# A change to a kernel

A Trainium2 kernel in raw Bass. Each change is traced through the code before it is run; then its result is given, and at the end why.

## The inputs

From the reference program:

~~~python
D_MODEL = 1024
BATCH = 1
SEQ = 1024
DEPTH = 1
DEC_BATCH = 8
DEC_SEQ = 4
PAST_LEN = 8192
PAGE_SIZE = 128
CONV_WIDTH = D_MODEL
CONV_K = 3
GDN_HEADS = 8
GDN_DK = 128
GDN_DV = 128
GDN_CONV_K = 4
GDN_CHUNK = 64
GDN_QK = GDN_HEADS * GDN_DK
GDN_V = GDN_HEADS * GDN_DV
GDN_CONV_CH = 2 * GDN_QK + GDN_V
MEM_TOKENS = 256
MEM_HEADS = 4
MEM_HEAD_DIM = D_MODEL // MEM_HEADS
MEM_Q = MEM_HEADS * MEM_HEAD_DIM
PEER_HEADS = 8
PEER_N_KEYS = 128
PEER_N_EXPERTS = PEER_N_KEYS * PEER_N_KEYS
PEER_D_KEY = 256
PEER_D_HALF = PEER_D_KEY // 2
PEER_TOPK = 16
PEER_BLOCK = 256
N_BRANCHES = 3
EPS = 1e-6
SPLITS = (CONV_WIDTH, CONV_WIDTH, CONV_WIDTH,
          GDN_QK, GDN_QK, GDN_V, GDN_V, GDN_HEADS, GDN_HEADS,
          MEM_Q, N_BRANCHES * D_MODEL)
IN_COLS = 3 * CONV_WIDTH + 2 * GDN_QK + 2 * GDN_V + 2 * GDN_HEADS + MEM_Q + N_BRANCHES * D_MODEL
kernel_name = 'hybrid_conv_gdn_mem_peer_step'
~~~

The reference program's inputs, by name, type and shape:

~~~text
x_prompt: float32 [1, 1024, 1024]
x_sample: float32 [8, 4, 1024]
mem_prompt: float32 [1, 256, 1024]
cache_mem_k: float32 [1, 8, 256, 4, 256]
cache_mem_v: float32 [1, 8, 256, 4, 256]
state_conv: float32 [1, 8, 2, 1024]
state_gdn_conv: float32 [1, 8, 3, 3072]
state_gdn: float32 [1, 8, 8, 128, 128]
norm_mix_g: float32 [1, 1024]
w_in: float32 [1, 1024, 11280]
conv_w: float32 [1, 3, 1024]
gdn_conv_w: float32 [1, 4, 3072]
gdn_a_log: float32 [1, 8]
gdn_dt_bias: float32 [1, 8]
gdn_norm_g: float32 [1, 128]
mem_norm_g: float32 [1, 1024]
w_mem_kv: float32 [1, 1024, 2048]
w_br_conv: float32 [1, 1024, 1024]
w_br_gdn: float32 [1, 1024, 1024]
w_br_mem: float32 [1, 1024, 1024]
w_out: float32 [1, 1024, 1024]
norm_ffn_g: float32 [1, 1024]
peer_w_q: float32 [1, 1024, 2048]
peer_sub_keys: float32 [1, 2, 8, 128, 128]
peer_u: float32 [1, 16384, 1024]
peer_v: float32 [1, 16384, 1024]
final_norm_g: float32 [1024]
~~~

## The kernel

This version passes the check below. Parts that the changes do not touch are left out, as marked.

~~~python
from contextlib import ExitStack
import concourse.bass as bass
from concourse import mybir
P = 128
F32 = mybir.dt.float32
F32R = mybir.dt.float32r
I32 = mybir.dt.int32
U32 = mybir.dt.uint32
ALU = mybir.AluOpType
ACT = mybir.ActivationFunctionType
X = mybir.AxisListType.X
ds = bass.ds
D = 1024
KT = D // P
TP = 1024
NB, TS = 8, 4
NS = NB * TS
N = TP + NS
NCH = 3
CH = N // NCH
NT = 9
CK, GK = 3, 4
H = 8
M = 256
MT = M // P
MH = 4
TOPK = 16
# ... lines 28 to 33 left out
A_GAIN = A_TAP + CK
A_ROWS = A_GAIN + 4
MIX, FFN, FINAL, MEM = range(4)
G_TAP = NB * (GK - 1)
G_ROWS = G_TAP + GK
A_OUT = (NB + 1) * (CK - 1)
G_OUT = (NB + 1) * (GK - 1)
def chunk(c):
    return slice(c * CH, (c + 1) * CH)
class Weights:
    def __init__(self, nc, ctx, name, slots_of=None):
        def sem(n):
            return nc.alloc_semaphore(f"{name}_{n}")
# ... lines 47 to 57 left out
        self.high = [ctx.enter_context(nc.sbuf_tensor(f"{name}_high{s}", [P, KT, P], F32R)) for s in range(2)]
        self.low = [ctx.enter_context(nc.sbuf_tensor(f"{name}_low{s}", [P, KT, P], F32R)) for s in range(2)]
def load_weights(sp, wt, dram, column, w, s, first=False):
# ... lines 61 to 65 left out
def cut_weights(pool, wt, s, turn, w, first=False):
# ... lines 67 to 74 left out
def multiply(pe, wt, high, low, banks, s, rows=P, cut=None):
# ... lines 76 to 86 left out
    def __init__(self, eng, sem, base=0):
        self.eng, self.sem, self.base, self.n = eng, sem, base, 0
# ... lines 89 to 110 left out
        def sb(name, shape):
            return ctx.enter_context(nc.sbuf_tensor("su_" + name, shape, F32))
        def sem(name):
            return nc.alloc_semaphore("su_" + name)
# ... lines 115 to 120 left out
        sq = sb("sq", [P, 3, CH])
        root, rinv = sb("root", [P, CH]), sb("rinv", [P, CH])
        full = sb("full", [P, 4, CH])
        ps_t = ctx.enter_context(nc.psum_tensor("su_t", [P, 3, 512], F32))
# ... lines 125 to 130 left out
        turned, mem_kept, x_kept, x_saved = sem("turned"), sem("mem_kept"), sem("x_kept"), sem("x_saved")
        squared, summed, rooted, inverted = sem("squared"), sem("summed"), sem("rooted"), sem("inverted")
# ... lines 133 to 135 left out
        block = ctx.enter_context(nc.Block())
# ... lines 137 to 224 left out
            def turn(kind, t):
                arrive(kind, t)
                size = P if kind == "mem" else x_size[t]
                for half in range(2):
                    q = 2 * t + half + (0 if kind == "mem" else 2 * MT)
                    bank_free(q)
                    for c in range(4):
                        at = (4 * half + c) * P
                        last = pe.transpose(ps_t[:, q % 3, c * P:c * P + size], slot(kind, t)[0:size, at:at + P],
                                            k["ident"][0:size, 0:size])
                    last.then_inc(turned, 1)
# ... lines 236 to 456 left out
    starts, total = {}, 0
    for name, tiles, _ in RUNS:
# ... lines 459 to 463 left out
        def sb(name, shape, dt=F32):
            return ctx.enter_context(nc.sbuf_tensor(name, shape, dt))
        def sem(name):
            return nc.alloc_semaphore(name)
        ps = ctx.enter_context(nc.psum_tensor("p_in", [P, 2, 4, 512], F32))
# ... lines 469 to 485 left out
        stored = [sem("stored0"), sem("stored1")]
# ... lines 487 to 489 left out
        block = ctx.enter_context(nc.Block())
# ... lines 491 to 506 left out
        def _(pool):
            with pool.Fori(1, total // 2) as i:
                for u in range(2):
                    cut_weights(pool, wt, u, i, 2 * i + u)
# ... lines 511 to 692 left out
SCALE = (D // MH) ** -0.5
# ... lines 694 to 698 left out
        def sb(name, shape, dt=F32):
            return ctx.enter_context(nc.sbuf_tensor(name, shape, dt))
        def sem(name):
            return nc.alloc_semaphore("ap_" + name)
        q = sb("ap_q", [P, 2, KT, P])
        probs = sb("ap_probs", [P, 2, MH, M])
        top, bias, total, inv = (sb("ap_" + n, [P, 2, MH]) for n in ("top", "bias", "total", "inv"))
# ... lines 706 to 708 left out
        ps_t = ctx.enter_context(nc.psum_tensor("ap_t", [P, MH * MT, P], F32))
        ps_o = ctx.enter_context(nc.psum_tensor("ap_o_ps", [P, KT, P], F32))
        landed = [sem("landed0"), sem("landed1")]
        stored = [sem("stored0"), sem("stored1")]
        scored, topped, biased, raised, own, normed, turned, kept, summed, out_kept = (
            sem(n) for n in ("scored", "topped", "biased", "raised", "own", "normed", "turned", "kept", "summed", "out_kept"))
        block = ctx.enter_context(nc.Block())
        @block.sync
        def _(sp):
            def load(t, s, first=False):
                if not first:
                    sp.wait_ge(scored, t - 1)
                sp.dma_start(q[:, s, :, :], tmp["mq"][:, :, ds(t * P, P)]).then_inc(landed[s], 16)
            for s in range(2):
                load(s, s, first=True)
            for b in range(NB):
                load_cache(sp, io, cache, cache_in, "cache_mem_k", b)
            with sp.Fori(1, tiles // 2) as i:
                for s in range(2):
                    load(2 * i + s, s)
        @block.gpsimd
        def _(pool):
            with pool.Fori(0, tiles // 2) as i:
                for s in range(2):
                    pool.wait_ge(out_kept, 2 * i + s + 1)
                    pool.dma_start(tmp["ym"][:, :, ds((2 * i + s) * P, P)], o[:, s, :, :]).then_inc(stored[s], 16)
            for s in range(2):
                pool.wait_ge(stored[s], 16 * (tiles // 2))
# ... lines 737 to 748 left out
            def values(i, s):
                t = 2 * i + s
                pe.wait_ge(normed, t + 1)
                for b in range(MH * MT):
                    last = pe.transpose(ps_t[:, b, :], probs[:, s, b // MT, (b % MT) * P:(b % MT + 1) * P], k["ident"][:, :])
                last.then_inc(turned, 1)
                pe.wait_ge(kept, t + 1)
                for c in range(KT):
                    for m in range(MT):
                        last = pe.matmul(ps_o[:, c, :], v_rows[:, m, c * P:(c + 1) * P], pT[:, s, (c // 2) * MT + m, :],
                                         start=(m == 0), stop=(m == MT - 1))
                last.then_inc(summed, 1)
# ... lines 761 to 807 left out
            def turn(i, kind=None):
                for s in range(2):
                    t = 2 * i + s
                    dve.wait_ge(scored, t + 1)
                    dve.reduce_max(top[:, s, :], ps_s[:, :, :], X).then_inc(topped, 1)
                    norm(t, s)
                    if s == 1:
                        outputs(i, t - 1, 0, first=(kind == "first"))
                    elif kind != "first":
                        outputs(i - 1, t - 1, 1, first=(kind == "second"))
# ... lines 818 to 822 left out
def attend_samples(nc, k, io, tmp, cache, cache_in):
    R = MH * TS
    with ExitStack() as ctx:
        def sb(name, shape, dt=F32):
            return ctx.enter_context(nc.sbuf_tensor(name, shape, dt))
        def sem(name):
            return nc.alloc_semaphore("as_" + name)
# ... lines 830 to 833 left out
        top, bias, total, inv = (sb("as_" + n, [P, 1]) for n in ("top", "bias", "total", "inv"))
        pT = sb("as_pT", [P, MT, P])
        o = sb("as_o", [P, KT, NS])
        ps_t = ctx.enter_context(nc.psum_tensor("as_t", [P, 4, 4, P], F32))
        ps_s = ctx.enter_context(nc.psum_tensor("as_s", [P, 512], F32))
        ps_o = ctx.enter_context(nc.psum_tensor("as_o_ps", [P, KT, NS], F32))
        q_in, zeroed, padded, turned, kept, kept_act, scored, summed, out_kept, stored = (
            sem(n) for n in ("q_in", "zeroed", "padded", "turned", "kept", "kept_act", "scored", "summed", "out_kept", "stored"))
        soft = sem("soft")
        block = ctx.enter_context(nc.Block())
        @block.sync
        def _(sp):
            sp.dma_start(q[:, :, :], tmp["mq"][:, :, TP:N]).then_inc(q_in, 16)
            for b in range(NB):
                sp.wait_ge(turned, 4 * (b + 1))
                load_cache(sp, io, cache, cache_in, "cache_mem_v", b)
            sp.wait_ge(out_kept, 1)
            sp.dma_start(tmp["ym"][:, :, TP:N], o[:, :, :]).then_inc(stored, 16)
            sp.wait_ge(stored, 16)
# ... lines 853 to 879 left out
        def _(act):
            for g in range(0, 4 * NB, 2):
                act.wait_ge(turned, g + 1)
                if g >= 8:
                    act.wait_ge(scored, g // 4 - 1)
                act.copy(kT[:, (g // 4) % 2, 4 * (g % 2):4 * (g % 2) + 4, (g // 2 % 2) * P:(g // 2 % 2 + 1) * P],
                         ps_t[:, g % 4, :, :]).then_inc(kept_act, 1)
            act.wait_ge(soft, 1)
            act.mul(bias[:, :], top[:, :], -SCALE).then_inc(soft, 1)
            act.wait_ge(soft, 2)
            act.activation(probs[:, :], ps_s[:, 0:M], ACT.Exp, bias=bias[:, 0:1], scale=SCALE,
                           accum_out=total[:, 0:1]).then_inc(soft, 1)
        @block.tensor
        def _(pe):
            def turn(b):
                pe.wait_ge(cache_in[b], 16)
                for g in range(4 * b, 4 * b + 4):
                    if g >= 4:
                        pe.wait_ge(kept if g % 2 else kept_act, (g - 4) // 2 + 1)
                    for c in range(4):
                        at = (4 * (g % 2) + c) * P
                        last = pe.transpose(ps_t[:, g % 4, c, :], cache[:, b, g // 2 % 2, at:at + P], k["ident"][:, :])
                    last.then_inc(turned, 1)
# ... lines 903 to 928 left out
HG = H // 2
# ... lines 930 to 932 left out
def over_columns(values, columns=P):
    return values.unsqueeze(2).broadcast_to([values.shape[0], values.shape[1], columns])
def decay_sums(nc, k):
    with ExitStack() as ctx:
        def sem(name):
            return nc.alloc_semaphore("sums_" + name)
        ps = ctx.enter_context(nc.psum_tensor("sums_ps", [P, 3, NT * H], F32))
        summed, masked, done = sem("summed"), sem("masked"), sem("done")
        block = ctx.enter_context(nc.Block())
        @block.tensor
        def _(pe):
            for n, mask in enumerate(("upto", "after", "ones")):
                last = pe.matmul(ps[:, n, :], k[mask][:, :], k["glog"][:, :, :], start=True, stop=True)
            last.then_inc(summed, 1)
        @block.scalar
        def _(act):
            act.wait_ge(summed, 1)
            act.activation(k["decays"][:, :, :, :], ps[:, :, :], ACT.Exp).then_inc(done, 1)
        @block.vector
        def _(dve):
            dve.wait_ge(done, 1)
            dve.tensor_tensor(k["beta_decay"][:, :, :], k["beta"][:, :, :], k["decays"][:, 0, :, :], ALU.mult)
# ... lines 955 to 967 left out
def delta_prompt(nc, k, io, tmp, S_seq, S_seq_in):
    chunks = TP // P
    NL = len(LEVELS)
    with ExitStack() as ctx:
        def sb(name, dt=F32):
            return [ctx.enter_context(nc.sbuf_tensor(f"dp_{name}{g}", [P, HG, P], dt)) for g in range(2)]
        def sem(name):
            return nc.alloc_semaphore("dp_" + name)
# ... lines 976 to 987 left out
        banks = ctx.enter_context(nc.psum_tensor("dp_ps", [P, 2, 4, HG, P], F32))
        landed = [sem("landed0"), sem("landed1")]
        stored = [sem("stored0"), sem("stored1")]
# ... lines 991 to 995 left out
        block = ctx.enter_context(nc.Block())
# ... lines 997 to 1043 left out
            def turn(out, src):
                for h in range(HG):
                    last = pe.transpose(out[:, h, :], src[:, h, :], k["ident"][:, :])
                return last
# ... lines 1048 to 1143 left out
        def _(act):
# ... lines 1145 to 1151 left out
            def root(n, g, summed, rooted, out):
# ... lines 1153 to 1214 left out
                    own.did(pool.tensor_tensor(weight[g][:, :, :], over_heads(k["after"][:, :]), over_columns(beta), ALU.mult))
# ... lines 1216 to 1235 left out
        def _(dve):
# ... lines 1237 to 1267 left out
            def chunk_turn(i, s, kind=None):
# ... lines 1269 to 1283 left out
                    dve.tensor_tensor(inv[g][:, :, :], over_heads(k["ident"][:, :]), Lm[g][:, 0, :, :], ALU.subtract)
                    dve.wait_ge(m["turned1"], n + 1)
                    dve.tensor_tensor(invT[g][:, :, :], over_heads(k["ident"][:, :]), B(g, 2), ALU.subtract).then_inc(m["inv_ready"], 1)
# ... lines 1287 to 1289 left out
                for lv in range(1, NL):
                    for g in range(2):
                        n = 2 * t + g
                        dve.wait_ge(m["grown"], level_at(t, lv - 1, g, NL - 1))
                        if lv < NL - 1:
                            at = blocks_of(inv[g], lv, 0)
                            dve.tensor_tensor(at, at, packed(B(g, 0), lv), ALU.subtract)
                        at = blocks_of(invT[g], lv, 1)
# ... lines 1298 to 1342 left out
def delta_samples(nc, k, io, tmp, S, S_in):
    levels = [s for s in LEVELS if s < TS]
    last_tile = NT - 1
    with ExitStack() as ctx:
        def sb(name, shape, dt=F32):
            return ctx.enter_context(nc.sbuf_tensor("ds_" + name, shape, dt))
        def sem(name):
            return nc.alloc_semaphore("ds_" + name)
        qkv = sb("qkv", [P, 3, H, NS])
        z = sb("z", [P, H, NS])
        upto, after = sb("upto", [NS, NS]), sb("after", [NS, NS])
        sq, root, rinv = sb("sq", [P, 2, H, NS]), sb("root", [P, 2, H, NS]), sb("rinv", [P, 2, H, NS])
# ... lines 1355 to 1358 left out
        sums, beta_decay = sb("sums", [NS, 2, H]), sb("beta_decay", [NS, H])
# ... lines 1360 to 1370 left out
        ps = ctx.enter_context(nc.psum_tensor("ds_ps", [P, 8, 512], F32))
        landed, made, did_pe, did_act, stored, S_step = (
# ... lines 1373 to 1376 left out
        block = ctx.enter_context(nc.Block())
        def cols(b, rows=P, n=NS):
            return ps[0:rows, b, 0:H * n].rearrange("p (h n) -> p h n", n=n)
        def wide(b, rows=NS):
# ... lines 1381 to 1383 left out
        def _(sp):
            sp.dma_start(qkv[:, :, :, :], tmp["qkv"][:, :, TP:N].rearrange("p (a h) n -> p a h n", h=H)).then_inc(landed, 16)
            sp.dma_start(z[:, :, :], tmp["z"][:, :, TP:N]).then_inc(landed, 16)
            sp.wait_ge(made, 21)
            sp.dma_start(tmp["yb"][:, :, TP:N], y[:, :, :]).then_inc(stored, 16)
            for h in range(H):
                sp.wait_ge(S_step, 2 * h + 2)
                sp.dma_start(io["out_gdn_s"][:, h].rearrange("b d e -> d b e"), S[:, :, h, :]).then_inc(stored, 16)
            sp.wait_ge(stored, 16 * (H + 1))
# ... lines 1393 to 1410 left out
            own.did(dve.tensor_tensor(after[:, :], k["after"][0:NS, 0:NS], k["same_seq"][:, :], ALU.mult))
# ... lines 1412 to 1434 left out
            dve.tensor_tensor(inv[:, :, :], over_heads(k["ident"][0:NS, 0:NS], H), Lm[:, 0, :, :], ALU.subtract)
            dve.wait_ge(did_pe, 4)
            own.did(dve.tensor_tensor(invT[:, :, :], over_heads(k["ident"][0:NS, 0:NS], H), cols(6, NS), ALU.subtract))
# ... lines 1438 to 1502 left out
            def turn(out, src, n):
                for h in range(H):
                    last = pe.transpose(out[:, h, :], src[:, h, :], k["ident"][0:n, 0:n])
                return last
# ... lines 1507 to 1551 left out
def multiply_by_rows(pe, wt, high, low, banks, s, cut=None, row_done=None):
# ... lines 1553 to 1564 left out
def merge_branches(nc, k, io, tmp, x2T, high, low, wt, wt_next, gain):
    stages = (("ya", "w_br_conv"), ("yb", "w_br_gdn"), ("ym", "w_br_mem"))
    W0 = 3 * KT
    units = NCH * KT
    with ExitStack() as ctx:
        def sb(name, shape, dt=F32):
            return ctx.enter_context(nc.sbuf_tensor("mb_" + name, shape, dt))
        def sem(name):
            return nc.alloc_semaphore("mb_" + name)
        ps = ctx.enter_context(nc.psum_tensor("mb_ps", [P, 2, 4, 512], F32))
        raw = sb("raw", [P, KT, N])
        gate = sb("gate", [P, 2, N])
# ... lines 1577 to 1581 left out
        root, rinv = gate[:, 0, chunk(0)], gate[:, 0, chunk(1)]
        sq = [gate[:, 1, chunk(n)] for n in range(NCH)]
# ... lines 1584 to 1591 left out
        squared, summed, rooted, inverted, normed, h_high_made, h_low_made, x2_out = (
            sem(n) for n in ("squared", "summed", "rooted", "inverted", "normed", "h_high_made", "h_low_made", "x2_out"))
        block = ctx.enter_context(nc.Block())
# ... lines 1595 to 1647 left out
        def _(pe):
# ... lines 1649 to 1672 left out
            def rows(u, kks, cut=False):
# ... lines 1674 to 1775 left out
        def _(dve):
# ... lines 1777 to 1781 left out
            def weigh(st, i, s):
# ... lines 1783 to 1786 left out
                for n in range(NCH):
                    at = merged[:, ds(c, 1), chunk(n)].rearrange("p o n -> p (o n)") if st == 0 else part[:, s, chunk(n)]
# ... lines 1789 to 1793 left out
            def weigh_last():
# ... lines 1795 to 1797 left out
                for n in range(NCH):
                    dve.tensor_tensor(part[:, 1, chunk(n)], ps[:, 1, n, 0:CH], gate[:, 1, chunk(n)], ALU.mult).then_inc(weighed, 1)
                    dve.wait_ge(weighed, n + 1)
                    at = merged[:, KT - 1, chunk(n)]
# ... lines 1802 to 1810 left out
            def scale(n, cs):
# ... lines 1812 to 1857 left out
ROUTE_TILES = 2 * H + 4
SPREAD_TILES = 44
STASHED = ROUTE_TILES + SPREAD_TILES
# ... lines 1861 to 1864 left out
class Acts:
    def __init__(self, nc, ctx):
        def sb(name, shape, dt=F32):
            return ctx.enter_context(nc.sbuf_tensor("ea_" + name, shape, dt))
        def sem(name):
            return nc.alloc_semaphore("ea_" + name)
        self.u_raw = sb("u_raw", [P, 2, D])
        self.uT_high = [sb(f"uT_high{s}", [P, KT, P], F32R) for s in range(2)]
        self.uT_low = [sb(f"uT_low{s}", [P, KT, P], F32R) for s in range(2)]
        self.coef = sb("coef", [P, 2, N])
        self.ps_t = ctx.enter_context(nc.psum_tensor("ea_t", [P, 2, 4, P], F32))
        self.banks = ctx.enter_context(nc.psum_tensor("ea_banks", [P, NCH, 512], F32))
        self.u_in = [sem("u_in0"), sem("u_in1")]
        self.u_turned, self.uT_high_made, self.uT_low_made = sem("u_turned"), sem("uT_high_made"), sem("uT_low_made")
        self.chunk_done, self.chunk_kept = sem("chunk_done"), sem("chunk_kept")
        self.stored = [sem("stored0"), sem("stored1")]
def load_u(eng, acts, io, e, s):
    eng.dma_start(acts.u_raw[:, s, :], io["peer_u"][ds(e * P, P), :]).then_inc(acts.u_in[s], 16)
def turn_u(pe, k, acts, half, s, first=False):
# ... lines 1884 to 1888 left out
        last = pe.transpose(acts.ps_t[:, c // 4, c % 4, :], acts.u_raw[:, s, c * P:(c + 1) * P], k["ident"][:, :])
# ... lines 1890 to 1900 left out
def raise_u(act, acts, io, e, s, before, more=True):
# ... lines 1902 to 1907 left out
        last = act.copy(acts.uT_high[s][:, 4 * b:4 * b + 4, :], acts.ps_t[:, b, :, :])
    last.then_inc(acts.uT_high_made, 1)
def gelu_chunk(act, acts, tmp, half, s, n, q, first=False):
# ... lines 1911 to 1914 left out
    if n == NCH - 1:
        act.wait_ge(acts.chunk_kept, q + 1)
        act.dma_start(tmp["acts"][ds(2 * half + s, 1), :, :].rearrange("o p n -> p (o n)"), acts.coef[:, s, :]).then_inc(acts.stored[s], 16)
def cut_u(dve, acts, e, s):
    dve.wait_ge(acts.uT_high_made, e + 1)
    for b in range(2):
        last = dve.tensor_tensor(acts.uT_low[s][:, 4 * b:4 * b + 4, :], acts.ps_t[:, b, :, :],
                                 acts.uT_high[s][:, 4 * b:4 * b + 4, :].bitcast(F32), ALU.subtract)
    last.then_inc(acts.uT_low_made, 1)
def acts_end(e):
    return 6 * e + 6 if e < 2 * H else 12 * H + 3 * (e - 2 * H) + 3
def top_experts(nc, k, io, tmp, high, low, room, picks, wt, acts):
# ... lines 1927 to 1929 left out
    with ExitStack() as ctx:
        def sb(name, shape, dt=F32):
            return ctx.enter_context(nc.sbuf_tensor("tk_" + name, shape, dt))
        def sem(name):
            return nc.alloc_semaphore("tk_" + name)
        ps = ctx.enter_context(nc.psum_tensor("tk_ps", [P, 3, 512], F32))
# ... lines 1936 to 1941 left out
        rows = free[:, 3 * NT * P:6 * NT * P].rearrange("q (t n c) -> q t n c", t=NT, n=3)
        cand = free[:, 6 * NT * P:6 * NT * P + NT * PAIRS].rearrange("q (t c) -> q t c", t=NT)
        top = [sb(f"top{s}", [P, NT, TOPK]) for s in range(2)]
        at = [sb(f"at{s}", [P, NT, TOPK], U32) for s in range(2)]
        keys_in = [sem("keys_in0"), sem("keys_in1")]
        turned, keysT_kept, padded = sem("turned"), sem("keysT_kept"), sem("padded")
# ... lines 1948 to 1950 left out
        sums = sb("sums", [P, NT, TOPK])
# ... lines 1952 to 1957 left out
        shifted, total, inv = sb("shifted", [P, NT, TOPK]), sb("total", [P, NT]), sb("inv", [P, NT])
# ... lines 1959 to 1961 left out
        block = ctx.enter_context(nc.Block())
        @block.sync
        def _(sp):
            for s in range(2):
                load_u(sp, acts, io, s, s)
            for w in range(tiles):
                if w >= 2:
                    sp.wait_ge(turned, w - 1)
                sp.dma_start(keys[:, w % 2, :], io["peer_sub_keys"][w % 2, w // 2]).then_inc(keys_in[w % 2], 16)
            with sp.Fori(1, tiles // 2) as i:
                for u in range(2):
                    load_weights(sp, wt, io["peer_w_q"], (2 * i + u) * P, 2 * i + u, u)
# ... lines 1974 to 1989 left out
        def _(pool):
            for s in range(2):
                pool.memset(qT[s][:, N:NT * P], 0.0).then_inc(padded, 1)
            cut_queries(pool, 1, 0)
            with pool.Fori(1, H - 1) as i:
                cut_queries(pool, i, 1)
                cut_queries(pool, i + 1, 0)
                pick_keys(pool, i - 1)
            cut_queries(pool, H - 1, 1)
            pick_keys(pool, H - 2)
            pick_keys(pool, H - 1)
# ... lines 2001 to 2003 left out
        def _(pe):
            def product(i, u, first=False):
                w, q = 2 * i + u, 12 * i + 6 * u
                pe.wait_ge(wt.low_made, w + 1)
                for n in range(NCH):
                    if not first:
                        pe.wait_ge(acts.chunk_kept, q + n - 2)
# ... lines 2011 to 2016 left out
            def scores(i, u, first=False):
                w = 2 * i + u
                pe.wait_ge(acts.chunk_kept, 12 * i + 6 * u + 3)
# ... lines 2020 to 2032 left out
            for w in range(tiles):
# ... lines 2034 to 2036 left out
                pe.transpose(ps[:, w % 2, 0:P], keys[:, w % 2, :], k["ident"][:, :]).then_inc(turned, 1)
# ... lines 2038 to 2064 left out
        def _(act):
# ... lines 2066 to 2072 left out
            def keep_q(i, u):
                for n in range(NCH):
                    act.wait_ge(acts.chunk_done, 12 * i + 6 * u + n + 1)
                    act.copy(qT[u][:, chunk(n)], acts.banks[:, n, 0:CH]).then_inc(acts.chunk_kept, 1)
# ... lines 2077 to 2116 left out
        def _(dve):
            cut_u(dve, acts, 0, 0)
            for w in range(tiles):
                dve.wait_ge(turned, w + 1)
# ... lines 2121 to 2150 left out
            def select(h, own):
                for a0, a1, nb, at0 in ((0, TOP_A, TOPK, 0), (TOP_A, TOPK, TOP_B, WIDE)):
                    one = top[0][:, :, a0:a1].unsqueeze(3).broadcast_to([P, NT, a1 - a0, nb])
                    two = top[1][:, :, 0:nb].unsqueeze(2).broadcast_to([P, NT, a1 - a0, nb])
                    pairs = cand[:, :, at0:at0 + (a1 - a0) * nb].rearrange("p t (a b) -> p t a b", b=nb)
# ... lines 2156 to 2175 left out
                dve.tensor_tensor(shifted[:, :, :], sums[:, :, :], over_columns(sums[:, :, 0], TOPK), ALU.subtract).then_inc(shifted_done, 1)
# ... lines 2177 to 2244 left out
def spread_gates(nc, k, io, tmp, high, low, room, picks, wt, acts):
    UN = 4
    BT = GATE_BLOCK
    blocks = N // BT
    units = 2 * BT // UN
    per_tile = units // 4
    SLOTS = 3
    with ExitStack() as ctx:
        def sb(name, shape, dt=F32):
            return ctx.enter_context(nc.sbuf_tensor("sg_" + name, shape, dt))
        def sem(name):
            return nc.alloc_semaphore("sg_" + name)
# ... lines 2257 to 2263 left out
        ps = ctx.enter_context(nc.psum_tensor("sg_ps", [P, SLOTS, UN, P], F32))
        cut, now_made, hot_made, spread, kept = (sem(n) for n in ("cut", "now_made", "hot_made", "spread", "kept"))
        stored = [sem("stored0"), sem("stored1")]
# ... lines 2267 to 2272 left out
        def _(dve):
# ... lines 2274 to 2277 left out
            def round_of(i, first=False):
                if not first:
                    dve.wait_ge(hot_made, units * i)
                dve.tensor_copy(now, chosen[:, :, ds(i * 2 * BT, 2 * BT)]).then_inc(now_made, 1)
                dve.wait_ge(now_made, i + 1)
                for r in range(units):
                    s = r % SLOTS
                    if not (first and r < SLOTS):
                        dve.wait_ge(spread, units * i + r - (SLOTS - 1))
                    for u in range(UN):
                        at = r * UN + u
# ... lines 2289 to 2301 left out
        def _(pe):
            def unit(i, r, first=False):
                s = r % SLOTS
                pe.wait_ge(hot_made, units * i + r + 1)
                if not (first and r < SLOTS):
                    pe.wait_ge(kept, units * i + r - (SLOTS - 1))
# ... lines 2308 to 2325 left out
        def _(act):
            def keep(i, r):
                act.wait_ge(spread, units * i + r + 1)
                at = r * UN % BT
                act.copy(out[r * UN // BT][:, :, at:at + UN], ps[:, r % SLOTS, :, :].rearrange("p n i -> p i n")).then_inc(kept, 1)
            def round_of(i, first=False):
                for r in range(units):
                    if r * UN % BT == 0 and not first:
                        act.wait_ge(stored[r * UN // BT], 16 * i)
# ... lines 2335 to 2345 left out
            for s in range(2):
                act.wait_ge(acts.stored[s], 16 * (STASHED // 2))
        @block.sync
        def _(sp):
            with sp.Fori(0, rounds) as i:
                for bs in range(2):
                    sp.wait_ge(kept, units * i + (bs + 1) * units // 2)
                    sp.dma_start(tmp["gates"][ds(2 * i + bs, 1), :, :, :].rearrange("o j i n -> j (o i) n"), out[bs]).then_inc(stored[bs], 16)
            for bs in range(2):
                sp.wait_ge(stored[bs], 16 * rounds)
def experts(nc, k, io, tmp, high, low, yT, acts, wt):
    pairs = STASHED // 2
    assert 2 * STASHED == NE // P
    units = KT * NCH
    STASH, LIVE = 0, 1
    with ExitStack() as ctx:
        def sb(name, shape, dt=F32):
            return ctx.enter_context(nc.sbuf_tensor("ex_" + name, shape, dt))
        def sem(name):
            return nc.alloc_semaphore("ex_" + name)
        gate = sb("gate", [P, 2, N])
        kept = sb("kept", [P, N])
        c_high = [[sb(f"c_high{a}{s}", [P, N], F32R) for s in range(2)] for a in range(2)]
        c_low = [[sb(f"c_low{a}{s}", [P, N], F32R) for s in range(2)] for a in range(2)]
        v_raw = wt.raw
        ps_y = ctx.enter_context(nc.psum_tensor("ex_y", [P, 3, 512], F32))
# ... lines 2372 to 2378 stand in the diff
            return 2 * g + s + (STASHED if kind == LIVE else 0)
        def first_chunk(g, s):
            return 3 * (STASHED + 2 * g + s) + 48
        @block.sync
        def _(sp):
            def load_gate(kind, g, s, slot, first=False):
                j = turn_of(kind, g, s)
                if not first:
                    sp.wait_ge(coef_low, j - 1)
                sp.dma_start(gate[:, slot, :].rearrange("p (b n) -> p b n", n=GATE_BLOCK),
                             tmp["gates"][:, :, ds(tile_of(kind, g, s), 1), :].rearrange("b j o n -> j b (o n)")).then_inc(gate_in[slot], 16)
            def load_kept(g, s, weighed_before=None):
                if weighed_before is not None:
                    sp.wait_ge(weighed, weighed_before)
                sp.dma_start(kept[:, :], tmp["acts"][ds(2 * g + s, 1), :, :].rearrange("o p n -> p (o n)")).then_inc(kept_in, 16)
            def load_v(kind, g, m):
                for s in range(2):
                    if m is not None:
                        sp.wait_ge(v_low_made, 2 * m + s - 1)
                    sp.dma_start(v_raw[:, s, :, :].rearrange("p c d -> p (c d)"),
                                 io["peer_v"][ds(tile_of(kind, g, s) * P, P), :]).then_inc(v_in[s], 16)
# ... lines 2400 to 2404 left out
            for c in range(KT):
                sp.dma_start(yT[:, c, :], tmp["x2T"][:, c, :]).then_inc(x2_in, 16)
            load_gate(LIVE, 0, 0, 0)
            def turn(g):
                load_gate(LIVE, g - 1, 1, 1)
                load_v(LIVE, g - 1, 2 * g - 1)
                load_gate(STASH, g, 0, 0)
                load_kept(g, 0, turn_of(STASH, g, 0) - 2)
                load_gate(STASH, g, 1, 1)
                load_v(STASH, g, 2 * g)
                load_kept(g, 1, turn_of(STASH, g, 0) + 1)
                load_gate(LIVE, g, 0, 0)
# ... lines 2417 to 2430 stand in the diff
                    c, n = q // NCH, q % NCH
# ... lines 2432 to 2442 stand in the diff
                products(g, 0)
                values(LIVE, 2 * g - 1, 4 * g)
                if not last:
                    turn_u(pe, k, acts, half + 1, 0)
                products(g, 1)
                values(STASH, 2 * g, 4 * g + 2)
            half = STASHED // 2
            turn_u(pe, k, acts, half, 1)
            products(0, 0)
            turn_u(pe, k, acts, half + 1, 0)
            products(0, 1)
            values(STASH, 0, 2, first=True)
# ... lines 2455 to 2461 stand in the diff
                for s in range(2):
                    act.wait_ge(v_in[s], 16 * m + 16)
                    if before is not None:
                        act.wait_ge(multiplied, before)
                    act.copy(v_high[s][:, :, :], v_raw[:, s, :, :]).then_inc(v_high_made, 1)
            def raise_coef(kind, g, s, slot):
                j = turn_of(kind, g, s)
                act.wait_ge(weighed, j + 1)
                act.copy(c_high[kind][s][:, :], gate[:, slot, :]).then_inc(coef_high, 1)
            def gelu(g, s, first=False):
                q = first_chunk(g, s)
                for n in range(NCH):
                    act.wait_ge(acts.chunk_done, q + n + 1)
                    if n == 0 and not first:
                        act.wait_ge(weighed, turn_of(LIVE, g - 1, s) + 1)
                    act.activation(acts.coef[:, s, chunk(n)], acts.banks[:, n, 0:CH], ACT.Gelu).then_inc(acts.chunk_kept, 1)
# ... lines 2478 to 2491 left out
                gelu(g, 1)
            raise_next(0, 1)
            raise_coef(STASH, 0, 0, 0)
            raise_v(0)
            gelu(0, 0, first=True)
            raise_coef(STASH, 0, 1, 1)
            raise_next(1, 0)
            raise_coef(LIVE, 0, 0, 0)
            gelu(0, 1, first=True)
            with act.Fori(1, pairs - 2) as g:
                turn(g)
            turn(pairs - 2, left=1)
# ... lines 2504 to 2510 stand in the diff
                dve.wait_ge(gate_in[slot], 16 * nth + 16)
                if kind == LIVE:
                    dve.wait_ge(acts.chunk_kept, first_chunk(g, s) + NCH)
                    coef = acts.coef[:, s, :]
                else:
                    dve.wait_ge(kept_in, 16 * (2 * g + s) + 16)
                    coef = kept[:, :]
                dve.tensor_tensor(gate[:, slot, :], gate[:, slot, :], coef, ALU.mult).then_inc(weighed, 1)
            def cut_coef(kind, g, s, slot):
                j = turn_of(kind, g, s)
                dve.wait_ge(coef_high, j + 1)
                dve.tensor_tensor(c_low[kind][s][:, :], gate[:, slot, :], c_high[kind][s][:, :].bitcast(F32), ALU.subtract).then_inc(coef_low, 1)
            def cut_v(m, s, v_high=wt.high, v_low=wt.low):
                dve.wait_ge(v_high_made, 2 * m + s + 1)
                dve.tensor_tensor(v_low[s][:, :, :], v_raw[:, s, :, :], v_high[s][:, :, :].bitcast(F32), ALU.subtract).then_inc(v_low_made, 1)
            def sum_up(m, a=0, b=units):
                for q in range(a, b):
                    c, n = q // NCH, q % NCH
                    dve.wait_ge(multiplied, m * units + q + 1)
                    at = yT[:, c, chunk(n)]
                    dve.tensor_tensor(at, at, ps_y[:, n, 0:CH], ALU.add).then_inc(summed, 1)
# ... lines 2532 to 2561 left out
            sum_up(0)
            with dve.Fori(1, pairs - 1) as g:
                turn(g)
            g = pairs - 1
            turn(g, last=True)
            m = 2 * g
            sum_up(m, 0, 6)
            weigh(LIVE, g, 1, 1, 2 * g + 1)
            sum_up(m, 6, 12)
            cut_coef(LIVE, g, 1, 1)
            sum_up(m, 12, 16)
            cut_v(m + 1, 0, acts.uT_high, acts.uT_low)
# ... lines 2574 to 2656 stand in the diff
    norm_mix_g=(1, D), w_in=(D, COL_GATE + 3 * D), conv_w=(CK, D), gdn_conv_w=(GK, 3 * D),
    gdn_a_log=(H,), gdn_dt_bias=(H,), gdn_norm_g=(P,), mem_norm_g=(1, D), w_mem_kv=(D, 2 * D),
    w_br_conv=(D, D), w_br_gdn=(D, D), w_br_mem=(D, D), w_out=(D, D), norm_ffn_g=(1, D),
    peer_w_q=(D, 2 * D), peer_sub_keys=(2, H, P, P), peer_u=(NE, D), peer_v=(NE, D), final_norm_g=(1, D))
OUTS = dict(
    out_y=(N, D), out_mem_k=(M, D), out_mem_v=(M, D), out_conv_p=(CK - 1, D), out_gconv_p=(GK - 1, 3 * D),
    out_gdn_p=(H, P, P), out_conv_s=(NB * (CK - 1), D), out_gconv_s=(NB * (GK - 1), 3 * D),
    out_gdn_s=(NB, H, P, P))
def build(nc, io):
    tmp = {name: nc.dram_tensor("tmp_" + name, shape, F32, kind="Internal").ap()
           for name, shape in dict(
               xT=(P, KT, N), ya=(P, KT, N), qkv=(P, 3 * KT, N), z=(P, KT, N), mq=(P, KT, N), gate=(P, 3 * KT, N),
               ym=(P, KT, N), yb=(P, KT, N), x2T=(P, KT, N), gates=(N // GATE_BLOCK, P, P, GATE_BLOCK),
               acts=(STASHED, P, N)).items()}
    with ExitStack() as ctx:
        def sb(name, shape, dt=F32):
            return ctx.enter_context(nc.sbuf_tensor(name, shape, dt))
# ... lines 2674 to 2678 left out
        def gain(n):
            return k["chan_a"][:, :, A_GAIN + n:A_GAIN + n + 1]
        with ExitStack() as memory:
            kT = memory.enter_context(nc.sbuf_tensor("kT", [P, KT, M], F32))
            v_rows = memory.enter_context(nc.sbuf_tensor("v_rows", [P, MT, D], F32))
            with nc.cleanup_on_exit(), ExitStack() as part:
# ... lines 2685 to 2689 left out
                with nc.sbuf_tensor("xT", [P, KT, N], F32) as xT, nc.sbuf_tensor("w_ab", [P, KT, 2 * H], F32) as w_ab:
                    start_up(nc, k, io, tmp, xT, high, low, wt, w_ab, w_ab_high, w_ab_low, kT, v_rows)
                project_in(nc, k, io, tmp, high, low, wt, w_ab_high, w_ab_low)
            with nc.cleanup_on_exit(), ExitStack() as part:
                cache = part.enter_context(nc.sbuf_tensor("cache", [P, NB, MT, D], F32))
                cache_in = [nc.alloc_semaphore(f"cache_in{b}") for b in range(NB)]
                attend_prompt(nc, k, io, tmp, kT, v_rows, cache, cache_in)
                attend_samples(nc, k, io, tmp, cache, cache_in)
        with nc.cleanup_on_exit(), ExitStack() as part:
# ... lines 2699 to 2702 left out
            S_seq_in = nc.alloc_semaphore("S_seq_in")
            delta_prompt(nc, k, io, tmp, S_seq, S_seq_in)
            delta_samples(nc, k, io, tmp, S_seq, S_seq_in)
        with nc.cleanup_on_exit(), nc.sbuf_tensor("yT", [P, KT, N], F32) as yT:
            with ExitStack() as part:
                high = part.enter_context(nc.sbuf_tensor("h2_high", [P, KT, N], F32R))
                low = part.enter_context(nc.sbuf_tensor("h2_low", [P, KT, N], F32R))
                with nc.cleanup_on_exit(), ExitStack() as streams:
                    wt_merge = Weights(nc, streams, "w_mb")
                    wt_keys = Weights(nc, streams, "w_tk", slots_of=wt_merge)
                    merge_branches(nc, k, io, tmp, yT, high, low, wt_merge, wt_keys, gain(FFN))
                    acts = Acts(nc, streams)
                    with nc.sbuf_tensor("picks", [P, 2 * NT * TOPK * TOPK], F32) as picks:
# ... lines 2716 to 2722 stand in the diff
    from concourse.bass_utils import run_bass_kernel_spmd as _run
    nc = _bacc.Bacc("TRN2", target_bir_lowering=False, num_devices=1)
    tokens = [_np.reshape(inputs[name], (-1, D)) for name in ("x_prompt", "x_sample")]
    named = dict(inputs, x=_np.concatenate(tokens), mem=inputs["mem_prompt"])
    io, arrays = {}, {}
    for name, shape in SHAPES.items():
        arrays["in_" + name] = _np.ascontiguousarray(_np.reshape(named[name], shape))
        io[name] = nc.dram_tensor("in_" + name, shape, F32, kind="ExternalInput").ap()
    for name, shape in OUTS.items():
        io[name] = nc.dram_tensor(name, shape, F32, kind="ExternalOutput").ap()
    build(nc, io)
    r = _run(nc, [arrays], core_ids=[0]).results[0]
# ... lines 2735 to 2739 left out
~~~

## The check

Each version is built for the chip and then run in the instruction-level simulator with its race detector on. The run must end, and the outputs must be finite and agree with the reference within bounds. A version can fail by a data race, a semaphore race, a deadlock, NaN or inf, wrong values, a read of memory that it has not written, or a refusal by the build. The simulator fills memory that was never written with NaN and refuses most reads of bytes that still belong to an earlier tile.

## Change 1, to the kernel above

~~~diff
--- before.py
+++ after.py
@@ -2372,7 +2372,23 @@
         x2_in, kept_in, weighed, coef_high, coef_low, v_high_made, v_low_made, multiplied, summed = (
             sem(n) for n in ("x2_in", "kept_in", "weighed", "coef_high", "coef_low", "v_high_made", "v_low_made", "multiplied", "summed"))
         gate_in, v_in = ([sem(f"{n}{s}") for s in range(2)] for n in ("gate_in", "v_in"))
+        out_total, out_root, out_rinv = (sb(n, [P, NT]) for n in ("out_total", "out_root", "out_rinv"))
+        gain_in, out_turned, out_squared, out_rooted, out_inverted, out_scaled = (
+            sem(n) for n in ("gain_in", "out_turned", "out_squared", "out_rooted", "out_inverted", "out_scaled"))
+        out_stored = [sem(f"out_stored{j}") for j in range(3)]
+        out_rows = [acts.u_raw[:, 0, :], acts.u_raw[:, 1, :], kept[:, 0:D]]
+        out_gain, out_squares = gate[:, 0, 0:D], acts.coef[:, 0, 0:D]
+        out_banks = [acts.ps_t[:, :, :, :].rearrange("p b c n -> p (b c) n"),
+                     acts.banks[:, 0:2, :].rearrange("p b (c n) -> p (b c) n", n=P),
+                     ps_y[:, 1:3, :].rearrange("p b (c n) -> p (b c) n", n=P)]
+        out_size = [P, P, CH - 2 * P]
+        LAST = 2 * pairs - 1
         block = ctx.enter_context(nc.Block())
+        turned_after = {q + 2: (q,) for q in range(KT)}
+        turned_after.update({2 * KT - 1: range(KT, KT + 4), 2 * KT: (KT + 4, KT + 5), 2 * KT + 1: (KT + 6, KT + 7),
+                             3 * KT - 1: range(2 * KT, 3 * KT)})
+        def last_bank(q):
+            return (acts.banks[:, 2, 0:CH], ps_y[:, 0, 0:CH])[q % 2]
         def turn_of(kind, g, s):
             return 4 * g + s + (2 if kind == LIVE else 0)
         def tile_of(kind, g, s):
@@ -2417,14 +2433,23 @@
             with sp.Fori(1, pairs) as g:
                 turn(g)
             load_gate(LIVE, pairs - 1, 1, 1)
-            load_v(LIVE, pairs - 1, 2 * pairs - 1)
+            load_v(LIVE, pairs - 1, LAST)
+            sp.wait_ge(coef_low, turn_of(LIVE, pairs - 1, 0) + 1)
+            sp.dma_start(out_gain, io["final_norm_g"].rearrange("o d -> (o d)").partition_broadcast(P)).then_inc(gain_in, 16)
+            for t in range(NT):
+                n, j = t // 3, t % 3
+                sp.wait_ge(out_scaled, t + 1)
+                at = n * CH + j * P
+                sp.dma_start(io["out_y"][at:at + out_size[j], :], out_rows[j][0:out_size[j], :]).then_inc(out_stored[j], 16)
+            for j in range(3):
+                sp.wait_ge(out_stored[j], 16 * NCH)
         @block.tensor
         def _(pe):
             def products(g, s):
                 e = STASHED + 2 * g + s
                 for n in range(NCH):
                     act_chunk(pe, acts, high, low, e, s, n, first_chunk(g, s) + n)
-            def values(kind, m, coefs, first=False, v_high=wt.high, v_low=wt.low):
+            def values(kind, m, coefs, first=False):
                 pe.wait_ge(coef_low, coefs)
                 pe.wait_ge(v_low_made, 2 * m + 2)
                 for q in range(units):
@@ -2432,11 +2457,37 @@
                     if not (first and q < 3):
                         pe.wait_ge(summed, m * units + q - 2)
                     for s in range(2):
-                        for x, y in ((v_high[s], c_high[kind][s]), (v_high[s], c_low[kind][s]), (v_low[s], c_high[kind][s])):
+                        for x, y in ((wt.high[s], c_high[kind][s]), (wt.high[s], c_low[kind][s]), (wt.low[s], c_high[kind][s])):
                             last = pe.matmul(ps_y[:, n, 0:CH], x[:, c, :], y[:, chunk(n)],
-                                             start=(s == 0 and x is v_high[0] and y is c_high[kind][0]),
-                                             stop=(s == 1 and x is v_low[1]))
+                                             start=(s == 0 and x is wt.high[0] and y is c_high[kind][0]),
+                                             stop=(s == 1 and x is wt.low[1]))
                     last.then_inc(multiplied, 1)
+            def turn_out(q):
+                n, c = q // KT, q % KT
+                pe.wait_ge(summed, LAST * units + q + 1)
+                for j in range(3):
+                    if n and c == 0:
+                        pe.wait_ge(out_scaled, 3 * (n - 1) + j + 1)
+                    at = n * CH + j * P
+                    last = pe.transpose(out_banks[j][0:out_size[j], c, :], yT[:, c, at:at + out_size[j]], k["ident"][:, :])
+                    if c == KT - 1:
+                        last.then_inc(out_turned, 1)
+            def last_values():
+                pe.wait_ge(coef_low, 4 * pairs)
+                pe.wait_ge(v_low_made, 2 * LAST + 2)
+                pe.wait_ge(acts.chunk_kept, first_chunk(pairs - 1, 1) + NCH)
+                pe.wait_ge(acts.uT_low_made, 2 * STASHED)
+                for q in range(units):
+                    n, c = q // KT, q % KT
+                    pe.wait_ge(summed, LAST * units + q - 1)
+                    for s in range(2):
+                        for x, y in ((acts.uT_high[s], c_high[LIVE][s]), (acts.uT_high[s], c_low[LIVE][s]), (acts.uT_low[s], c_high[LIVE][s])):
+                            last = pe.matmul(last_bank(q), x[:, c, :], y[:, chunk(n)],
+                                             start=(s == 0 and x is acts.uT_high[0] and y is c_high[LIVE][0]),
+                                             stop=(s == 1 and x is acts.uT_low[1]))
+                    last.then_inc(multiplied, 1)
+                    for earlier in turned_after.get(q, ()):
+                        turn_out(earlier)
             def turn(g, last=False):
                 half = STASHED // 2 + g
                 turn_u(pe, k, acts, half, 1)
@@ -2455,7 +2506,7 @@
             with pe.Fori(1, pairs - 1) as g:
                 turn(g)
             turn(pairs - 1, last=True)
-            values(LIVE, 2 * pairs - 1, 4 * pairs, v_high=acts.uT_high, v_low=acts.uT_low)
+            last_values()
         @block.scalar
         def _(act):
             def raise_v(m, before=None, v_high=wt.high):
@@ -2504,7 +2555,15 @@
             turn(pairs - 1, left=0)
             raise_coef(LIVE, pairs - 1, 1, 1)
             act.wait_ge(acts.chunk_done, first_chunk(pairs - 1, 1) + NCH)
-            raise_v(2 * pairs - 1, v_high=acts.uT_high)
+            raise_v(LAST, v_high=acts.uT_high)
+            for t in range(NT):
+                size = out_size[t % 3]
+                act.wait_ge(out_turned, t + 1)
+                act.activation(out_squares[0:size, :], out_banks[t % 3][0:size, :, :].rearrange("p c n -> p (c n)"), ACT.Square,
+                               accum_out=out_total[0:size, t:t + 1]).then_inc(out_squared, 1)
+                act.wait_ge(out_squared, t + 1)
+                act.activation(out_root[0:size, t:t + 1], out_total[0:size, t:t + 1], ACT.Sqrt, bias=k["eps"][0:size, 0:1],
+                               scale=1.0 / D).then_inc(out_rooted, 1)
         @block.vector
         def _(dve):
             def weigh(kind, g, s, slot, nth):
@@ -2574,83 +2633,31 @@
             sum_up(m, 16, 20)
             cut_v(m + 1, 1, acts.uT_high, acts.uT_low)
             sum_up(m, 20, units)
-            sum_up(m + 1)
-def norm_rows_out(nc, k, yT, gain_dram, dram):
-    with ExitStack() as ctx:
-        def sb(name, shape):
-            return ctx.enter_context(nc.sbuf_tensor("ro_" + name, shape, F32))
-        def sem(name):
-            return nc.alloc_semaphore("ro_" + name)
-        SLOTS = 3
-        gain = sb("gain", [P, D])
-        sq = sb("sq", [P, 3, N])
-        total = sb("total", [1, NT * P])
-        root, rinv = sb("root", [P, NT]), sb("rinv", [P, NT])
-        rows = sb("rows", [P, SLOTS, D])
-        ps = ctx.enter_context(nc.psum_tensor("ro_ps", [P, 2, 2, 512], F32))
-        row_sums = ctx.enter_context(nc.psum_tensor("ro_row_sums", [1, NCH, 512], F32))
-        sums = ctx.enter_context(nc.psum_tensor("ro_sums", [P, NT], F32))
-        gain_in, squared, summed, row_kept, in_columns, rooted, inverted, turned, scaled = (
-            sem(n) for n in ("gain_in", "squared", "summed", "row_kept", "in_columns", "rooted", "inverted", "turned", "scaled"))
-        stored = [sem(f"stored{s}") for s in range(SLOTS)]
-        size = [min(P, N - t * P) for t in range(NT)]
-        block = ctx.enter_context(nc.Block())
-        @block.tensor
-        def _(pe):
-            def turn(t):
-                if t >= 2:
-                    pe.wait_ge(scaled, t - 1)
+            def sum_last(n, c):
+                q = n * KT + c
+                dve.wait_ge(multiplied, LAST * units + q + 1)
+                at = yT[:, c, chunk(n)]
+                dve.tensor_tensor(at, at, last_bank(q), ALU.add).then_inc(summed, 1)
+            def scale_out(t):
+                size = out_size[t % 3]
+                dve.wait_ge(out_rooted, t + 1)
+                dve.reciprocal(out_rinv[0:size, t:t + 1], out_root[0:size, t:t + 1]).then_inc(out_inverted, 1)
+                dve.wait_ge(out_inverted, t + 1)
+                if t == 0:
+                    dve.wait_ge(gain_in, 16)
+                if t >= 3:
+                    dve.wait_ge(out_stored[t % 3], 16 * (t // 3))
+                dve.scalar_tensor_tensor(out=out_rows[t % 3][0:size, :],
+                                         in0=out_banks[t % 3][0:size, :, :].rearrange("p c n -> p (c n)"),
+                                         scalar=out_rinv[0:size, t:t + 1], in1=out_gain[0:size, :],
+                                         op0=ALU.mult, op1=ALU.mult).then_inc(out_scaled, 1)
+            for n in range(NCH):
                 for c in range(KT):
-                    last = pe.transpose(ps[0:size[t], t % 2, c // 4, (c % 4) * P:(c % 4 + 1) * P],
-                                        yT[:, c, t * P:t * P + size[t]], k["ident"][:, :])
-                last.then_inc(turned, 1)
-            for c in range(KT):
-                pe.wait_ge(squared, c + 1)
-                for n in range(NCH):
-                    last = pe.matmul(row_sums[0:1, n, 0:CH], k["ones"][:, 0:1], sq[:, c % 3, chunk(n)],
-                                     start=(c == 0), stop=(c == KT - 1))
-                last.then_inc(summed, 1)
-            turn(0)
-            pe.wait_ge(row_kept, 1 + NCH)
-            for t in range(NT):
-                last = pe.matmul(sums[:, t:t + 1], total[0:1, t * P:(t + 1) * P], k["ones"][0:1, 0:1], start=True, stop=True)
-            last.then_inc(in_columns, 1)
-            for t in range(1, NT):
-                turn(t)
-        @block.scalar
-        def _(act):
-            for c in range(KT):
-                if c >= 3:
-                    act.wait_ge(summed, c - 2)
-                act.activation(sq[:, c % 3, :], yT[:, c, :], ACT.Square).then_inc(squared, 1)
-            act.wait_ge(in_columns, 1)
-            act.activation(root[:, :], sums[:, :], ACT.Sqrt, bias=k["eps"][:, 0:1], scale=1.0 / D).then_inc(rooted, 1)
-        @block.vector
-        def _(dve):
-            dve.memset(total[:, N:NT * P], 0.0).then_inc(row_kept, 1)
-            dve.wait_ge(summed, KT)
-            for n in range(NCH):
-                dve.tensor_copy(total[:, chunk(n)], row_sums[0:1, n, 0:CH]).then_inc(row_kept, 1)
-            dve.wait_ge(rooted, 1)
-            dve.reciprocal(rinv[:, :], root[:, :]).then_inc(inverted, 1)
-            dve.wait_ge(inverted, 1)
-            dve.wait_ge(gain_in, 16)
-            for t in range(NT):
-                dve.wait_ge(turned, t + 1)
-                if t >= SLOTS:
-                    dve.wait_ge(stored[t % SLOTS], 16 * (t // SLOTS))
-                dve.scalar_tensor_tensor(out=rows[0:size[t], t % SLOTS, :],
-                                         in0=ps[0:size[t], t % 2, :, :].rearrange("p b n -> p (b n)"),
-                                         scalar=rinv[0:size[t], t:t + 1], in1=gain[0:size[t], :],
-                                         op0=ALU.mult, op1=ALU.mult).then_inc(scaled, 1)
-        @block.sync
-        def _(sp):
-            sp.dma_start(gain[:, :], gain_dram.rearrange("o d -> (o d)").partition_broadcast(P)).then_inc(gain_in, 16)
-            for t in range(NT):
-                sp.wait_ge(scaled, t + 1)
-                sp.dma_start(dram[t * P:t * P + size[t], :], rows[0:size[t], t % SLOTS, :]).then_inc(stored[t % SLOTS], 16)
-            for s in range(SLOTS):
-                sp.wait_ge(stored[s], 16 * len(range(s, NT, SLOTS)))
+                    sum_last(n, c)
+                    if n and c in (3, 5, 6):
+                        scale_out(3 * (n - 1) + (c - 3) // 2 + (c == 6))
+            for t in range(NT - 3, NT):
+                scale_out(t)
 SHAPES = dict(
     x=(N, D), mem=(M, D), cache_mem_k=(NB, M, MH, D // MH), cache_mem_v=(NB, M, MH, D // MH),
     state_conv=(NB, CK - 1, D), state_gdn_conv=(NB, GK - 1, 3 * D), state_gdn=(NB, H, P, P),
@@ -2716,7 +2723,6 @@
                         top_experts(nc, k, io, tmp, high, low, yT, picks, wt_keys, acts)
                         spread_gates(nc, k, io, tmp, high, low, yT, picks, wt_merge, acts)
                     experts(nc, k, io, tmp, high, low, yT, acts, wt_merge)
-            norm_rows_out(nc, k, yT, io["final_norm_g"], io["out_y"])
 def kernel(**inputs):
     import numpy as _np
     import concourse.bacc as _bacc
~~~

### Trace

1. Hunks in order.
   - Setup: three [P, 9] tiles `out_total`, `out_root`, `out_rinv`; nine semaphores; views of `acts.u_raw`, `kept`, `gate` slot 0, `acts.coef` slot 0; PSUM views `out_banks`; the schedule `turned_after`; `last_bank`.
   - SP: the gain load, nine row stores, final waits.
   - PE: `values` loses its v arguments; `turn_out` and `last_values` are new.
   - ACT: Square and Sqrt per tile after `raise_v(LAST, ...)`.
   - DVE: `sum_last` and `scale_out` replace `sum_up(m + 1)`.
   - `norm_rows_out` and its call go.

2. Numbers: N = 1056, CH = 352, KT = 8, units = 24, STASHED = 20 + 44 = 64, pairs = 32, LAST = 63. `out_size` = 128, 128, 96, and 96 = 352 - 256. Row starts n*352 + j*128 give 0, 128, 256, 352, 480, 608, 704, 832, 960, and the last ends at 1056. Every row of `out_y` is stored once.

3. PSUM: `acts.ps_t` is 2 x 4 x 128 fp32, two banks; `acts.banks` three; `ps_y` three; eight in all. `out_banks` uses both `ps_t` banks, `acts.banks` 0 and 1, and `ps_y` 1 and 2. `last_bank` uses `acts.banks` 2 for even q and `ps_y` 0 for odd q. Do the transposes and the last products share a bank? They do not. The merged view "(b c) n" has b stride 512 = 4 x 128, so it is regular.

4. Are those banks free when first written? `last_values` waits `acts.chunk_kept` for `first_chunk(31, 1) + 3` = 3*127 + 48 + 3 = 432, the value the last LIVE `weigh` also waits for, so the gelu reads of `acts.banks` are over. `acts.uT_low_made` >= 128 covers tiles e = 0 to 127, and `cut_u` is the last reader of `ps_t`, itself after `uT_high_made`. For q = 0 the wait is `summed` >= 63*24 - 1; it writes `acts.banks` 2, not `ps_y`. At q = 1 it is 63*24, so all earlier `ps_y` reads are over before `ps_y` 0 is written. `turn_out(0)` waits 63*24 + 1, which frees `ps_y` 1 and 2.

5. Alternation of the two accumulation banks: unit q waits `summed` >= 1512 + q - 1, meaning sum q - 2 is done, the previous user of that bank. q = 2 waits for sum 0; q = 23 waits for sum 21. `sum_last` waits `multiplied` >= 1512 + q + 1. Six matmuls form a group: start only where x is `uT_high[0]` and y is `c_high[LIVE][0]`, stop only on `uT_low[1]`. One group is open per bank, and no transpose enters these banks.

6. Column and chunk order changed from c = q // 3 to c = q % 8. PE uses `x[:, c, :]` with `chunk(n)`, and DVE uses q = n*8 + c with the same bank function. They agree. Is the in-place `yT` add safe against the preceding `sum_up`? Slice (c 7, n 0) was last written as old unit 21; new unit 7 needs `multiplied` 1520, which PE reaches only after `summed` 1518. Ordered through PE. The tightest, new unit 0, touches the slice of old unit 0, long finished.

7. Transpose schedule. After q = 2 to 9, `turn_out(0..7)` runs, each waiting for its own sum, two units behind. After 15: 8 to 11; after 16: 12, 13; after 17: 14, 15; after 23: 16 to 23. All 24 appear once. At c = 7, j = 0, 1, 2 each increment `out_turned`, giving the count 3n + j + 1. The Trainium skill states that matmuls complete in program order, so the increment on the c = 7 transpose covers c = 0 to 6.

8. Is there a cycle between PE and DVE? `scale_out(0)` comes after sum 11 and needs `out_turned` 1, issued after q = 9. c = 5 gives tile 1 after sum 13; c = 6 gives (3//2) + 1 = 2 after sum 14. PE after q = 15 waits `out_scaled` 1, 2, 3; DVE can reach these with products up to 14. PE q = 15 itself waits for sum 13, which follows `scale_out(0)` only. In the middle, `scale_out(3)` follows sum 19 and needs `out_turned` 4 from `turn_out(15)` after q = 17, whose wait is sum 15. Before the end, `scale_out(5)` follows sum 22; `turn_out(16)` after q = 23 waits `out_scaled` 4 to 6. `turn_out(23)` waits sum 23, which DVE does after `scale_out(5)`. Then tiles 6 to 8 follow. No cycle.

9. Bank reuse for n = 1: before the first write into `out_banks[j]`, PE waits `out_scaled` >= 3*0 + j + 1, and that scale came after `out_rooted`, so both the ACT and the DVE readers are done. Collision within a round? The skill's rule concerns two engines in one bank and quadrant. PE writes bank pair j = 1 while ACT squares pair 0; DVE scales tile t only after its Square ended; ACT meanwhile is on another pair. `sum_last` reads `last_bank`, which is in no pair. Clear.

10. ACT: Square reads [size, 1024] of PSUM, legal for ScalarE, and writes `acts.coef` slot 0 with `accum_out` to column t. Its own `out_squared` wait precedes Sqrt and also the next write of `out_squares`. The last reader of `coef` slot 0 is LIVE `weigh` for s = 0, before the `coef_low` 128 that PE waits on. Rows past 96 of a short tile are never read, since all uses carry 0:size.

11. DVE: reciprocal then `out_inverted` wait before the scalar operand is read, which closes the stale-scalar hazard the skill warns of. The multiply has one PSUM tensor input, SBUF gain and scalar, all starting at partition 0. Legal.

12. Borrowed rows: `u_raw` was last read by PE `turn_u`, before `out_turned` on the same queue. `kept` was last read by a STASH `weigh`, whose chain through `coef_low` PE has awaited. Reuse at t = 3 waits `out_stored[0]` 16 and at t = 6 waits 32; one store per semaphore is in flight, since the next awaits a scale that awaits the earlier store. The end waits 48. Single meaning throughout.

13. Gain: the load into `gate` slot 0 waits `coef_low` >= `turn_of(LIVE, 31, 0)` + 1 = 127. `cut_coef(LIVE, 31, 0, 0)` is the last reader of slot 0, after `raise_coef` read it; the final LIVE tile uses slot 1. The DVE body of that turn is left out, but `load_gate`'s `j - 1` wait relies on the same count. The first scale waits `gain_in` 16.

14. SP and ACT order: `load_v` stays before the gain wait; `raise_v(LAST, ...)` precedes the Square loop, so PE's `v_low_made` 128 can be met. No other printed caller passes `v_high` to `values`.

15. Space. Printed, with `wt.raw` taken as 8192: `yT` 33792, h2 pair 67584, weights 24576, acts 33024, experts 46464, total 205440 bytes. The limit is about 208 KiB, leaving about 7,400 for the constants, whose lines are left out. The addition is 3 x 36 = 108 bytes before any padding. The total cannot be formed, so a small build risk remains. Nine semaphores are new in `experts`, and the removed function held twelve.

16. Weighing: the riskiest access is the transpose of chunk 1 into a bank still being read, closed by `pe.wait_ge(out_scaled, 3 * (n - 1) + j + 1)`. Sums, gain and row arithmetic match the old result. A pass is forecast; the unseen part is the SBUF remainder.

Verdict before the run: it passes the check (chance of passing: 87 in 100).

### Result

The version passed the check. It also gave the right result on a Trainium2 chip.

## Why change 1 passed

A near version deadlocked:

~~~text
DeadlockException: Deadlock detected!
simulate(): machine quiescent with 55 timeline(s) still parked — deadlock:
  core 0 I-15812: parked on SemWait { wait: SyncWait { sync_type: semaphore, id: 193, ant_name: Some("ex_out_scaled"), wait_mode: sem_ge_imm, wait_value: Some(1), wait_reg: None }, receive_overhead_ns: 0 }
  core 0 I-17461: parked on SemWait { wait: SyncWait { sync_type: semaphore, id: 193, ant_name: Some("ex_out_scaled"), wait_mode: sem_ge_imm, wait_value: Some(1), wait_reg: None }, receive_overhead_ns: 29 }
~~~

From that version to this one:

~~~diff
--- before.py
+++ after.py
@@ -2385,4 +2385,7 @@
         LAST = 2 * pairs - 1
         block = ctx.enter_context(nc.Block())
+        turned_after = {q + 2: (q,) for q in range(KT)}
+        turned_after.update({2 * KT - 1: range(KT, KT + 4), 2 * KT: (KT + 4, KT + 5), 2 * KT + 1: (KT + 6, KT + 7),
+                             3 * KT - 1: range(2 * KT, 3 * KT)})
         def last_bank(q):
             return (acts.banks[:, 2, 0:CH], ps_y[:, 0, 0:CH])[q % 2]
@@ -2484,8 +2487,6 @@
                                              stop=(s == 1 and x is acts.uT_low[1]))
                     last.then_inc(multiplied, 1)
-                    if q >= 2:
-                        turn_out(q - 2)
-                for q in range(units - 2, units):
-                    turn_out(q)
+                    for earlier in turned_after.get(q, ()):
+                        turn_out(earlier)
             def turn(g, last=False):
                 half = STASHED // 2 + g
@@ -2654,6 +2655,6 @@
                 for c in range(KT):
                     sum_last(n, c)
-                    if n and c in (3, 5, 7):
-                        scale_out(3 * (n - 1) + (c - 3) // 2)
+                    if n and c in (3, 5, 6):
+                        scale_out(3 * (n - 1) + (c - 3) // 2 + (c == 6))
             for t in range(NT - 3, NT):
                 scale_out(t)
~~~

The riskiest part is the ring between PE and DVE over the reused transpose banks. `turn_out(8)` is n = 1, c = 0, so it waits `pe.wait_ge(out_scaled, 3 * (n - 1) + j + 1)`, first for 1. `scale_out(0)` provides that count, and DVE issues it only after `sum_last(1, 3)`, unit 11. That sum waits for product 11.

In the near version `turn_out(q - 2)` ran after every unit, so `turn_out(8)` stood after product 10. PE waited for scale 1 before issuing product 11, and DVE waited for product 11 before scale 1. The message shows two waits on `ex_out_scaled` for 1. They are likely PE in `turn_out(8)` and SP waiting to store row tile 0; it does not say which id is which.

The passing version defers by `turned_after`: entry `2 * KT - 1` puts `turn_out(8)` to `turn_out(11)` after product 15. DVE needs only products up to 14 to finish `scale_out(2)`, so counts 1 to 3 arrive. The second round, `turn_out(16)`, comes after product 23, and `scale_out(5)` needs sum 22. Moving the third scale from c = 7 to c = 6 is not what breaks the ring: product 15 also precedes `turn_out(8)`. That mix was not run. The rule is from the code: a wait must not stand before an instruction its signal depends on.

The trace in hindsight. The forecast was right. Step 8 decided it: it placed `turn_out(8)` after q = 15 and found scales 1 to 3 reachable "with products up to 14", which is the ordering the near version lacked.

Step 6 is false in "The tightest, new unit 0": the distance from old unit 3c + n to new unit 8n + c of the next pass is 24 + 7n - 2c. It is 24 for unit 0 and smallest, 10, for unit 7. Its closure through PE still holds.

Steps 13 and 15 rested partly on left-out lines, the DVE turn body and the constants. The result settles the space doubt: the build fitted. It also leaves no reported race on the gain slot.

To carry over. When transposes are interleaved with products on PE and reuse banks that DVE frees, list for each bank-free wait the last product that DVE must see before it can signal, and check that PE issues that product before the wait.
